# A change to a kernel

A Trainium2 kernel in raw Bass. Each change is traced through the code before it is run; then its result is given, and at the end why.

## The inputs

From the reference program:

~~~python
D_MODEL = 1024
BATCH = 1
SEQ = 512
DEPTH = 1
DEC_BATCH = 8
DEC_SEQ = 16
PAST_LEN = 512
CHUNK = 64
Q_BLOCK = 128
HEAD_DIM = 64
A_HEADS = 8
A_KV_HEADS = 2
A_REP = A_HEADS // A_KV_HEADS
IDX_HEADS = 4
IDX_DIM = 64
TOPK_MAX = 256
B_HEADS = 8
N_BRANCH = 2
ROPE_THETA = 10000.0
N_EXPERTS = 16
N_GROUPS = 4
EXP_PER_GROUP = N_EXPERTS // N_GROUPS
TOP_K = 2
D_EXPERT = 512
RMS_EPS = 1e-6
A_WIDTH = A_HEADS * HEAD_DIM
B_WIDTH = B_HEADS * HEAD_DIM
IN_SIZES = (A_WIDTH, A_KV_HEADS * HEAD_DIM, A_KV_HEADS * HEAD_DIM, IDX_HEADS * IDX_DIM, IDX_DIM,
            IDX_HEADS, B_WIDTH, B_WIDTH, B_WIDTH, N_BRANCH * D_MODEL)
N_IN = sum(IN_SIZES)
kernel_name = "hybrid_dsa_stickbreak_moe_stream_step"
_drawn_inputs = setup_inputs
def setup_inputs(seed: int = 0) -> dict:
    key = jax.random.key(seed)
    ks = jax.random.split(key, 24)
    def nrm(k, shape, scale):
        return jax.random.normal(k, shape, jnp.float32) * scale
    return {
        "x_prompt": nrm(ks[0], (BATCH, SEQ, D_MODEL), 1.0),
        "x_sample": nrm(ks[1], (DEC_BATCH, DEC_SEQ, D_MODEL), 1.0),
        "cache_a_k": nrm(ks[2], (DEPTH, DEC_BATCH, PAST_LEN, A_KV_HEADS, HEAD_DIM), 1.0),
        "cache_a_v": nrm(ks[3], (DEPTH, DEC_BATCH, PAST_LEN, A_KV_HEADS, HEAD_DIM), 1.0),
        "cache_idx_k": nrm(ks[4], (DEPTH, DEC_BATCH, PAST_LEN, IDX_DIM), 1.0),
        "cache_b_k": nrm(ks[5], (DEPTH, DEC_BATCH, PAST_LEN, B_HEADS, HEAD_DIM), 1.0),
        "cache_b_v": nrm(ks[6], (DEPTH, DEC_BATCH, PAST_LEN, B_HEADS, HEAD_DIM), 1.0),
        "c_prompt": nrm(ks[7], (BATCH, D_MODEL), 1.0),
        "c_sample": nrm(ks[8], (DEC_BATCH, D_MODEL), 1.0),
        "norm1_g": 1.0 + nrm(ks[9], (DEPTH, D_MODEL), 0.02),
        "norm2_g": 1.0 + nrm(ks[10], (DEPTH, D_MODEL), 0.02),
        "w_ada": nrm(ks[11], (DEPTH, D_MODEL, 6 * D_MODEL), 0.5 * D_MODEL ** -0.5),
        "b_ada": nrm(ks[12], (DEPTH, 6 * D_MODEL), 0.01),
        "w_in": nrm(ks[13], (DEPTH, D_MODEL, N_IN), D_MODEL ** -0.5),
        "qn_g": 1.0 + nrm(ks[14], (DEPTH, HEAD_DIM), 0.02),
        "kn_g": 1.0 + nrm(ks[15], (DEPTH, HEAD_DIM), 0.02),
        "w_branch_a": nrm(ks[16], (DEPTH, A_WIDTH, D_MODEL), A_WIDTH ** -0.5),
        "w_branch_b": nrm(ks[17], (DEPTH, B_WIDTH, D_MODEL), B_WIDTH ** -0.5),
        "w_out": nrm(ks[18], (DEPTH, D_MODEL, D_MODEL), D_MODEL ** -0.5),
        "w_router": nrm(ks[19], (D_MODEL, N_EXPERTS), D_MODEL ** -0.5),
        "b_router": nrm(ks[20], (N_EXPERTS,), 0.01),
        "w_exp_gate": nrm(ks[21], (DEPTH, N_EXPERTS, D_MODEL, D_EXPERT), D_MODEL ** -0.5),
        "w_exp_up": nrm(ks[22], (DEPTH, N_EXPERTS, D_MODEL, D_EXPERT), D_MODEL ** -0.5),
        "w_exp_down": nrm(ks[23], (DEPTH, N_EXPERTS, D_EXPERT, D_MODEL), D_EXPERT ** -0.5),
    }
def setup_inputs(seed=0):
    import zlib
    import numpy as np
    out = dict(_drawn_inputs(seed))
    spreads = {}
    factors = {'norm1_g': 2.948, 'qn_g': 8.0, 'kn_g': 3.014}
    for name, (base, spread) in spreads.items():
        noise = np.random.default_rng([zlib.crc32(name.encode()), seed]).standard_normal(out[name].shape)
        drawn = base * np.exp(spread * noise) if base else spread * noise
        out[name] = __import__('jax').numpy.asarray(drawn.astype(out[name].dtype))
    for name, factor in factors.items():
        out[name] = (out[name] * factor).astype(out[name].dtype)
    return out
~~~

## The kernel

This version passes the check below. Parts that the changes do not touch are left out, as marked.

~~~python
from contextlib import ExitStack
import numpy as np
import concourse.bass as bass
from concourse import mybir
F32 = mybir.dt.float32
BF16 = mybir.dt.bfloat16
I32 = mybir.dt.int32
U32 = mybir.dt.uint32
ALU = mybir.AluOpType
ACT = mybir.ActivationFunctionType
X = mybir.AxisListType.X
P = 128
# ... lines 13 to 15 left out
DEC_B, DEC_S, PAST = 8, 16, 512
NT = SEQ // P + DEC_B * DEC_S // P
TOK = NT * P
SMP = NT - 1
# ... lines 20 to 24 left out
NE, NG, EPG = 16, 4, 4
# ... lines 26 to 39 left out
UNIT = 64
UNITS = NE + 2 * TOK // UNIT
# ... lines 42 to 47 left out
O_QB = O_F + 5120
O_KB = O_QB + 2560
O_VB = O_KB + 2560
O_VA = O_VB + 2560
O_OA = O_VA + 640
# ... lines 53 to 59 stand in the diff
O_ST = O_MB + 960
O_TMP = O_ST + 180
N_TMP = 9830
MEM = O_TMP + N_TMP
def host_constants():
# ... lines 65 to 68 left out
    own = (i[:, None] // DEC_S) == (i[None, :] // DEC_S)
    own_batch = np.where(own, 0.0, OUT_OF_REACH).astype(np.float32)
    cf = np.zeros((P, NCF), np.float32)
    cf[:, 0:512] = np.concatenate([ident, neg_tri, neg_ones, own_batch], 1)
    cf[:, 512:528] = np.arange(16)
    cf[:, 528:544] = np.arange(16) // EPG
    cf[:, 544:544 + UNITS] = np.arange(UNITS)
# ... lines 76 to 83 stand in the diff
    cf[:, c + UNITS + 1 + P] = i // UNIT
    cb = np.zeros((P, NCB), np.float32)
    cb[:, 0:128] = ident
    cb[:, 128:256] = np.where(i[:, None] < i[None, :], 0.0, -BIG)
    cb[:, 256:384] = np.where((i[None, :] // CHUNK) <= (i[:, None] // CHUNK), 0.0, -BIG)
# ... lines 89 to 100 left out
    return {
        "const_f": cf,
# ... lines 103 to 105 left out
def build(nc, a, o, scratch):
    ctx = ExitStack()
    with ctx:
        def sem(name):
            return ctx.enter_context(nc.semaphore(name))
        mem = ctx.enter_context(nc.sbuf_tensor("mem", [P, MEM], F32))
        ps = ctx.enter_context(nc.psum_tensor("ps", [P, 8 * 512], F32))
        def view(at, n, pat=None, **dims):
            v = mem[:, at:at + n]
            return v if pat is None else v.rearrange(pat, **dims)
        def bview(at, n, pat=None, **dims):
            v = mem[:, at:at + n // 2].bitcast(BF16)
            return v if pat is None else v.rearrange(pat, **dims)
# ... lines 119 to 124 left out
        slab_no = {s: n for n, s in enumerate(slabs)}
# ... lines 126 to 139 left out
        assert O_QB + 2 * SLAB <= O_OA
        x1 = view(O_H, 5120, "p (t n) -> p t n", t=NT)
        ident = view(O_CF, 128)
        neg_tri = view(O_CF + 128, 128)
        neg_ones = view(O_CF + 256, 128)
        own_batch = view(O_CF + 384, 128)
        iota_e = view(O_CF + 512, 16)
        group_e = view(O_CF + 528, 16)
# ... lines 148 to 157 stand in the diff
        before_b = bview(O_CB + 192, 128)
        ones_b = bview(O_CB + 256, 128)
        pick_b = bview(O_CB + 320, 1024, "p (b n) -> p b n", b=DEC_B)
        newmask_b = bview(O_CB + 832, 1024, "p (b n) -> p b n", b=DEC_B)
        mb_at = {1: 0, 2: 128, 3: 320, 4: 576}
        mask_bias = {q: bview(O_MB + mb_at[q], P * (q + 1)) for q in (1, 2, 3)}
        mask_bias[SMP] = bview(O_MB + mb_at[4], SKEYS)
# ... lines 165 to 177 left out
        assert 3 * P + 16 + 2 * KD * NCOND <= 6 * P
        m9 = view(O_OA + 1280 + 16 * P, 12 * P, "p (i n) -> p i n", i=12)
        s9T = view(O_OA + 1280 + 28 * P, KD * 32, "p (k n) -> p k n", k=KD)
        assert 1280 + 28 * P + KD * 32 <= 5120
        ht = [view(O_TMP + 1024 * i, 1024) for i in range(2)]
        c9 = view(O_TMP + 6144, 1024)[0:NCOND]
        s9 = view(O_TMP + 7168, 1024)[0:NCOND]
        NTK = 15 * HD + IH
        tok = view(O_TMP, 5 * NTK, "p (t n) -> p t n", t=NT)
        t0 = O_TMP + 5 * NTK
# ... lines 188 to 192 left out
        score = {q: view(O_TMP + sc_at[q], P * (q + 1)) for q in (1, 2, 3)}
        score[SMP] = view(O_TMP + sc_at[4], SKEYS + SPAD)
        O_IX = O_TMP + 1152 + SKEYS + SPAD
# ... lines 196 to 198 left out
        assert O_IX + 2560 + 5120 <= MEM
        prob = [view(O_TMP + 1024 * i, 640) for i in range(2)]
        probT = [view(O_TMP + 2048 + 1024 * i, 640, "p (c q) -> p c q", q=P) for i in range(2)]
        prob_g = [view(O_TMP + 1024 * i, 1024, "p (g s) -> p g s", g=AKV) for i in range(2)]
        probT_g = [view(O_TMP + 2048 + 1024 * i, 1024, "p (g s) -> p g s", g=AKV) for i in range(2)]
        assert 4096 <= O_IX + 2560 - O_TMP
# ... lines 205 to 209 left out
        ebuf_s = [view(O_TMP + 640 * i, SKEYS) for i in range(2)]
        att_s = [view(O_TMP + 1280 + 640 * i, SKEYS) for i in range(2)]
        esum = [view(O_TMP + 6144 + 384 * i, 384) for i in range(2)]
        zrows = [view(O_TMP + 2560 + SKEYS * i, SKEYS) for i in range(2)]
        ob_rows = [view(O_TMP + 6912 + P * i, P) for i in range(2)]
        kcT = [view(O_F + 2048 * i, 2048, "p (j s) -> p j s", j=NPAIR) for i in range(2)]
        qb_bd = view(O_F + 4096, 1024, "p (b j c) -> p b j c", b=DEC_B, j=NPAIR)
        g1 = {False: view(O_TMP, 1024), True: view(O_TMP + 1024, 1024)}
        bc2 = {False: view(O_TMP + 2048, 2048), True: view(O_TMP + 4096, 2048)}
        g2 = {False: view(O_TMP + 2048, 1024), True: view(O_TMP + 3072, 1024)}
        gated = [view(O_TMP + 6144 + 512 * i, 512) for i in range(2)]
        sg = [[view(O_TMP + 7168 + 640 * i + 320 * j, 320) for j in range(2)] for i in range(2)]
        gb = [[view(O_TMP + 8448 + 640 * i + 320 * j, 320) for j in range(2)] for i in range(2)]
        h2 = [view(O_TMP + 7168 + 1024 * i, 1024) for i in range(2)]
# ... lines 224 to 226 left out
        rt = O_TMP + 4096
        R3 = {}
        for n, name in enumerate("lg aff bi ing bm oh1 oh2 pr sb t1 t2".split()):
# ... lines 230 to 233 left out
        for n, name in enumerate("p q r s m1 u v m2".split()):
# ... lines 235 to 242 left out
        gidx = view(rt, 5); eidx = view(rt + 5, 10, "p (t i) -> p t i", t=NT)
        rmx = view(rt + 15, 5); rsm = view(rt + 20, 5); rrc = view(rt + 25, 5)
        aw = [view(rt + 30 + 5 * i, 5) for i in range(2)]
        den = view(rt + 40, 5); rden = view(rt + 45, 5)
# ... lines 247 to 255 stand in the diff
        sel_b = bview(rt + 290, 80, "p (t e) -> p t e", t=NT)
        found = view(rt + 330, 2 * NT * UNITS, "p (c j) -> p c j", j=UNITS)
        over = view(rt + 330, NE * 9, "p (e k) -> p e k", k=9)
        assert rt + 330 + 2 * NT * UNITS <= O_TMP + 7168
        ids = view(st, 2 * (UNITS + TOK // UNIT + 2), "p (j a) -> p j a", a=2).bitcast(U32)
# ... lines 261 to 263 left out
        unit_w = view(st + 130, UNITS + TOK // UNIT)
        assert 130 + UNITS + TOK // UNIT <= 180
        mw_at = [SLAB * (slab_no[("bra",)] % NSLAB), SLAB * (slab_no[("brb",)] % NSLAB), O_QB, O_QB + SLAB,
                 SLAB * (slab_no[("wo", 0)] % NSLAB), SLAB * (slab_no[("wo", 1)] % NSLAB), O_F, O_QB + 2 * SLAB, O_TMP + N_TMP - SLAB]
        assert O_QB + 3 * SLAB <= 33792 and rt + 330 <= O_TMP + N_TMP - SLAB
        mw = [view(i, SLAB) for i in mw_at]
        hx = view(O_TMP, HALF)
        hxT = view(O_TMP + 512, HALF, "p (c r) -> p c r", r=P)
        sil = [view(O_TMP + 1024 + 128 * i, 128) for i in range(2)]
        hid = [view(O_TMP + 1280 + 128 * i, 128) for i in range(2)]
        hidT = [view(O_TMP + 1536 + 128 * i, 128) for i in range(2)]
        yj = view(33792, HALF)
        ysum = [view(1024 * t, 1024) for t in range(NT)]
        zeros = view(O_TMP + 8470, 1024)
# ... lines 278 to 288 left out
        def out_rows(name, t):
            p_, s_ = rows2[name]
            return s_[0:P, :] if t == SMP else p_[P * t:P * (t + 1), :]
        def by_k(w, c, n, k=KD):
            return w[:, c:c + n].rearrange("(k p) n -> p k n", k=k)
        def slab_moves(s, n):
# ... lines 295 to 318 left out
            return [(v[:, w], a[n_][0, s[1]].rearrange("(c p) h d -> p c (h d)", p=P))
                    for w, n_ in enumerate(("cache_b_k", "cache_b_v"))]
        slab_ld = [sem(f"slab_loaded{i}") for i in range(NSLAB)]
        slab_used = sem("slab_used")
        landed, total = [], [0] * NSLAB
        for n, s in enumerate(slabs):
# ... lines 325 to 327 left out
        def plan(key, slot, own_signal=False):
            place[key] = (slot, used[slot])
            used[slot] += 1
            if not own_signal:
                used_full[slot] += 1
                nfull[key] = used_full[slot]
# ... lines 334 to 397 left out
        for j in range(NPAIR):
            plan(("bO", j), 6 + j % 2, own_signal=True)
        marks["a"] = list(used)
        for b in range(DEC_B):
            plan(("kaT", b), b)
        for u in range(NA + 3):
            if u < NA:
                plan(("L", u), (0, 2)[u % 2])
            if 2 <= u < NA + 2:
                plan(("T", u - 2), 4)
            if u >= 3 and (u - 3 == 0 or a_group(u - 3) != a_group(u - 4)):
                plan(("O", a_group(u - 3)), 6 + a_group(u - 3) % 2, own_signal=True)
        marks["b_sample"] = list(used)
        for i in range(NU, NB):
            for j in range(NPAIR):
                plan(("kcT", i, j), 2 if j % 2 == 0 else 5)
            plan(("bO", 4 + i - NU), 6 + i % 2, own_signal=True)
        marks["m"] = list(used)
        for i in range(16):
            for j in range(4):
                plan(("mg", i, j), 4 * (i % 2) + j)
        marks["o"] = list(used)
        for t in range(NT):
            for n in range(2):
                plan(("wo", t, n), (2 * t + n) % 4)
        for t in range(NT):
            for h in range(2):
                plan(("h2T", t, h), 4 + h)
            plan(("lg", t), 6)
# ... lines 427 to 432 stand in the diff
        def may_fill(key):
            s, k = place[key]
            if k:
                nc.tensor.wait_ge(free[s], k)
            return bank(s)
        def filled(key, ins):
            ins.then_inc(full[place[key][0]], 1)
        def result(eng, key):
            eng.wait_ge(full[place[key][0]], nfull[key])
            return bank(place[key][0])
# ... lines 443 to 446 left out
        (c_ld, cb_ld, c9_ld, rows_ld, m9_st0, m9_st1, rot_ld, rows_st, kb_st0, kb_st1, bc2_ld,
         x1_ld,  h2_st0, h2_st1, g2_ld, entries_ready, out_st,
         ro_st0, ro_st1) = (
            sem(n) for n in "c_ld cb_ld c9_ld rows_ld m9_st0 m9_st1 rot_ld rows_st kb_st0 kb_st1 bc2_ld "
                            "x1_ld h2_st0 h2_st1 g2_ld entries_ready out_st "
                            "ro_st0 ro_st1".split())
# ... lines 453 to 455 left out
        act_did, dve_did, pool_did = sem("act_did"), sem("dve_did"), sem("pool_did")
        (rows_zero, m9_first, modT_ready, hT_act, hT_dve) = (
            sem(n) for n in "rows_zero m9_first modT_ready hT_act hT_dve".split())
        (s9_ready, s9T_ready, m9_raw, m9_ready, h_sums, h_ready, sq_ready, ss10_ready,
         rms10_ready, ro_ready, qibd_ready, relu_used, kbt_ready, vb_ready, mask_ready) = (
            sem(n) for n in "s9_ready s9T_ready m9_raw m9_ready h_sums h_ready sq_ready ss10_ready "
                            "rms10_ready ro_ready qibd_ready relu_used "
                            " kbt_ready vb_ready mask_ready".split())
        (qabd_ready, nmax_ready, exp_ready, prob_ready, pT_act, pT_dve, av_done) = (
            sem(n) for n in " qabd_ready nmax_ready exp_ready prob_ready pT_act pT_dve av_done".split())
        (qbbd_ready, z_full, l_ready, sp_ready, cum_full, att_ready, kcT_act, kcT_dve, bv_done, ob_ready, ob_full,
         zq_full, zq_ready) = (
            sem(n) for n in "qbbd_ready z_full l_ready sp_ready cum_full att_ready kcT_act kcT_dve bv_done ob_ready "
                            "ob_full zq_full zq_ready".split())
        (sg_ready, gb_ready, merged, merge_read, x1_ready, sum2_ready, h2_ready, h2T_ready, e_in, e_out,
# ... lines 471 to 476 stand in the diff
        wr_ld, brb_ld = sem("wr_ld"), sem("brb_ld")
        idx_in_ready, idx_out_ready, hx_ld, x_full, hxT_ready = (
            sem(n) for n in "idx_in_ready idx_out_ready hx_ld x_full hxT_ready".split())
        gate_full, up_full, sil_done, hid_done, hT_full, hidT_done = (
            [sem(f"{n}{i}") for i in range(2)] for n in "gate_full up_full sil_done hid_done hT_full hidT_done".split())
        down_full, yj_ready, y_st = (sem(n) for n in "down_full yj_ready y_st".split())
        held = {e: sem(f"held_{e}") for e in ("act", "dve", "pe", "pool")}
        zeros_ready, zeros_st, y_all = sem("zeros_ready"), sem("zeros_st"), sem("y_all")
        tile_ld = [sem(f"tile_loaded{t}") for t in range(NT)]
# ... lines 486 to 491 left out
            def settle(self):
                self.eng.wait_ge(self.s, self.n)
        def two_banks(sl):
            return ps[:, 512 * sl:512 * sl + 1024].rearrange("p (g n) -> p g n", g=2)
        def bcast(v, shape, axis):
            return v.unsqueeze(axis).broadcast_to(shape)
        def bo_group(i):
            return i // SMP if i < NU else 4 + i - NU
        def pair_block(i):
            return i // SMP, SMP - 1 - i % SMP
# ... lines 502 to 515 left out
        def _(sp):
            sp.dma_start(c9[0:1, :], a["c_prompt"]).then_inc(c9_ld, 16)
            sp.dma_start(c9[1:NCOND, :], a["c_sample"]).then_inc(c9_ld, 16)
            sp.dma_start(view(O_CF, NCF), a["const_f"]).then_inc(c_ld, 16)
            for n_, at in (("b_ada", 0), ("norm1_g", 48), ("norm2_g", 56)):
                row = a[n_].rearrange("a (r n) -> (a r) n", n=P)
                sp.dma_start(rows_t[at:at + row.shape[0]], row).then_inc(rows_ld, 16)
            sp.wait_ge(rows_zero, 1)
            for i, n_ in enumerate(("qn_g", "kn_g")):
                sp.dma_start(rows_t[64 + i:65 + i, 0:HD], a[n_]).then_inc(rows_ld, 16)
            for t in range(NT):
                sp.dma_start(xt[:, t, :], xs if t == SMP else xp[P * t:P * t + P, :]).then_inc(tile_ld[t], 16)
            for n, s in enumerate(slabs):
                if n >= NSLAB:
                    sp.wait_ge(slab_used, n - NSLAB + 1)
                for dst, src in slab_moves(s, n):
                    sp.dma_start(dst, src).then_inc(slab_ld[n % NSLAB], 16)
                if n == NSLAB:
                    sp.dma_start(view(O_CB, NCB // 2), a["const_b"]).then_inc(cb_ld, 16)
                if s == ("brb",):
                    sp.wait_ge(bv_done, NB)
                    sp.wait_ge(rows_st, 160)
                    for g in range(2):
                        sp.dma_start(gx[g], by_k(w_in, COL["gl"] + D * g + 512, 512)).then_inc(gx_ld[g], 16)
            def expert_part(e, w):
                k = 3 * (e % 3) + w
                src = a[("w_exp_gate", "w_exp_up", "w_exp_down")[w]][0, e].rearrange("(k p) n -> p k n", p=P)
                sp.dma_start(mw[k].rearrange("p (k n) -> p k n", k=4 if w == 2 else KD), src).then_inc(w_ld[k], 16)
            sp.wait_ge(merge_read, 1)
# ... lines 545 to 547 left out
            sp.wait_ge(wo_done, 1)
            expert_part(1, 1)
            expert_part(1, 2)
            expert_part(2, 0)
            sp.wait_ge(e_in, 1)
            expert_part(2, 1)
            sp.wait_ge(slots_ready, 1)
# ... lines 555 to 560 stand in the diff
                    sp.wait_ge(part_used, e - 2)
                    expert_part(e, w)
# ... lines 563 to 572 stand in the diff
            g = nc.gpsimd
            pool.dma_start(rot, a["rotary"]).then_inc(rot_ld, 16)
            def second_scale(i):
                m = m9[:, i, :]
                pool.wait_ge(m9_raw, i - 7)
                own(g.tensor_scalar(m, m, 1.0, None, ALU.add))
                own.settle()
                g.tensor_tensor(m, m, g9[:, i - 8, :], ALU.mult).then_inc(m9_ready, 1)
            g.memset(zeros, 0.0).then_inc(zeros_ready, 1)
            for t in range(NT):
# ... lines 583 to 589 left out
                pool.dma_start(out_rows("ak", t), rs_[:, 512:640]).then_inc(ro_st[t % 2], 16)
                pool.dma_start(out_rows("ix", t), rs_[:, 896:960]).then_inc(ro_st[t % 2], 16)
                pool.dma_start(out_rows("av", t), va[:, t, :]).then_inc(rows_st, 16)
            for t in range(NT):
                pool.wait_ge(vb_ready, t + 1)
                pool.dma_start(out_rows("bv", t), vb[:, t, :]).then_inc(rows_st, 16)
            ada_rows(pool, 4, 4, m9_st[1])
            second_scale(8)
            for t in range(NT):
                pool.wait_ge(kbt_ready, t + 1)
                pool.dma_start(out_rows("bk", t), kbt[t % 2]).then_inc(kb_st[t % 2], 16)
# ... lines 601 to 607 left out
            for i in range(16):
                m, h = i // 2, i % 2
                pool.wait_ge(gb_ready, i + 1)
                g.tensor_tensor(mergedT[:, m, 320 * h:320 * h + 320], gb[i % 2][0], gb[i % 2][1],
                                ALU.add).then_inc(merged, 1)
            pool.wait_ge(merge_read, 1)
            pool.dma_start(x1[:, 0:SMP, :], xp.rearrange("(t p) n -> p t n", p=P)).then_inc(x1_ld, 16)
            pool.dma_start(x1[:, SMP, :], xs).then_inc(x1_ld, 16)
            pool.dma_start(brb, a["b_router"].unsqueeze(0).broadcast_to([P, NE])).then_inc(y_st, 16)
            pool.dma_start(wr, a["w_router"].rearrange("(k p) n -> p k n", k=KD)).then_inc(wr_ld, 16)
# ... lines 618 to 623 stand in the diff
            pool.wait_ge(h2_st[0], 48)
            pool.wait_ge(h2_st[1], 32)
            def hold(sm, v):
                pool.wait_ge(sm, v)
                pool.sem_inc(held["pool"], 1)
            def gather(u, n):
                g.tensor_copy(idx_in, ids[:, u, 0:1].rearrange("p j a -> p (j a)")).then_inc(idx_in_ready, 1)
# ... lines 631 to 637 left out
            for e in range(NE):
                n = g.value_load(unit_n[0:1, e:e + 1], min_val=1, max_val=TOK // UNIT)
                at = g.value_load(unit_0[0:1, e:e + 1], min_val=0, max_val=UNITS - 1)
                with pool.Fori(0, n) as i:
                    u = at + i
                    hold(x_full, u + 2)
                    gather(bass.ds(u + 2, 1), u + 3)
                    hold(yj_ready, u + 1)
                    g.tensor_copy(idx_out, ids[:, bass.ds(u, 1), 1:2].rearrange("p j a -> p (j a)")).then_inc(idx_out_ready, 1)
                    hold(idx_out_ready, u + 1)
                    pool.indirect_dma_start(y_halves, bass.IndirectOffsetOnAxis(ap=idx_out, axis=0), yj, None,
                                            compute_op=ALU.add).then_inc(y_st, 16)
# ... lines 650 to 655 stand in the diff
            pool.wait_ge(kb_st[0], 48)
            pool.wait_ge(kb_st[1], 32)
        @block.scalar
        def _(act):
            own = Own(act, act_did)
# ... lines 661 to 664 left out
            def copy_out(key, dst, src=None, scale=1.0):
                r = result(act, key)
                ins = s.activation(dst, r if src is None else src, ACT.Copy, scale=scale)
# ... lines 668 to 671 left out
            def ada(i):
                r = result(act, ("ada", i))
                own(s.activation(m9[:, i, :], r[:, 0:P], ACT.Copy))
# ... lines 675 to 682 left out
            for t in range(NT):
                r = result(act, ("h1T", t, 0))
                read(("h1T", t, 0), s.activation(hT[:, 0:4, P * t:P * t + P],
                                                 r.rearrange("p (k q) -> p k q", k=4), ACT.Copy))
# ... lines 687 to 697 left out
            for t in range(NT):
                r = result(act, ("qa", t))
                read(("qa", t), s.activation(tok[:, t, 0:512], r, ACT.Copy))
            for t in range(NT):
                r = result(act, ("kvq", t))
                own(s.activation(tok[:, t, 512:640], r[:, 0:128], ACT.Copy))
                own(s.activation(va[:, t, :], r[:, 128:256], ACT.Copy))
                read(("kvq", t), s.activation(tok[:, t, 640:896], r[:, 256:512], ACT.Copy))
            ada(4)
            ada(5)
            for t in range(NT):
                r = result(act, ("kiwi", t))
                was_read(act, ("kvq", t))
                read(("kiwi", t), s.activation(tok[:, t, 896:964], r[:, 0:68], ACT.Copy))
# ... lines 712 to 718 left out
            def turned(key):
                if key in TURN_AFTER:
                    t = TURN_AFTER[key]
                    for h in range(2):
                        r = result(act, ("roT", t, h))
                        read(("roT", t, h), s.activation(featT[:, 4 * h:4 * h + 4, P * t:P * t + P],
                                                         r.rearrange("p (k q) -> p k q", k=4), ACT.Copy))
# ... lines 726 to 808 left out
            for i in range(NA + 2):
# ... lines 810 to 827 left out
                if i >= 2 and i % 2 == 0:
# ... lines 829 to 834 left out
                    if u < NP_A:
                        own(s.activation(probT_g[u % 2][:, :, 0:w], two_banks(sl)[:, :, 0:w], ACT.Copy))
                    else:
                        own(s.activation(probT[u % 2].rearrange("p c q -> p (c q)")[:, 0:w],
                                         ps[:, 512 * sl:512 * sl + w], ACT.Copy))
# ... lines 840 to 842 left out
            def b_keys(i):
                for j in (0, 2):
                    r = result(act, ("kcT", i, j))
                    own(s.activation(kcT[i % 2][:, j, :], r, ACT.Copy))
# ... lines 847 to 869 left out
            for t in range(NT + 1):
                if t < NT:
                    act.wait_ge(x1_ready, t + 1)
                    own(s.activation(sq_junk, x1[:, t, :], ACT.Square, accum_out=ssum2[:, t:t + 1]))
                    own.settle()
                    s.activation(rstd2[:, t:t + 1], ssum2[:, t:t + 1], ACT.Sqrt, scale=1.0 / D, bias=eps).then_inc(sum2_ready, 1)
                if t >= 1:
# ... lines 877 to 879 left out
                    for h in range(2):
                        r = result(act, ("h2T", u, h))
                        own(s.activation(h2T[u % 2][:, 4 * h:4 * h + 4, :], r.rearrange("p (k q) -> p k q", k=4), ACT.Copy))
                        own.settle()
                        act.sem_inc(free[place[("h2T", u, h)][0]], 1)
                    act.sem_inc(h2T_ready, 1)
# ... lines 886 to 891 stand in the diff
            for e in range(NE):
                if e == 0:
                    act.wait_ge(jobs_ready, 1)
                n = s.value_load(unit_n[0:1, e:e + 1], min_val=1, max_val=TOK // UNIT)
                at = s.value_load(unit_0[0:1, e:e + 1], min_val=0, max_val=UNITS - 1)
                with act.Fori(0, n) as i:
                    u = at + i
# ... lines 899 to 903 left out
                    s.activation(yj, bank(7), ACT.Copy, scale=unit_w[:, bass.ds(u, 1)]).then_inc(yj_ready, 1)
# ... lines 905 to 907 left out
        def _(dve):
            own = Own(dve, dve_did)
            v = nc.vector
            def step(ins):
                own(ins)
                own.settle()
# ... lines 914 to 923 left out
            own(v.tensor_scalar(gains[:, 0:AH, :], bcast(r[:, P:P + HD], [P, AH, HD], 1), HD ** -0.5, None, ALU.mult))
            own(v.tensor_copy(gains[:, AH:AH + AKV, :], bcast(r[:, P + HD:2 * P], [P, AKV, HD], 1)))
# ... lines 926 to 929 left out
            step(v.reciprocal(rstd, rstd))
            for t in range(NT + 1):
                if t < NT:
                    if t >= 2:
                        result(dve, ("h1T", t - 2, 1))
                    v.tensor_scalar(ht[t % 2], xt[:, t, :], rstd[:, t:t + 1], None, ALU.mult).then_inc(h_ready, 1)
# ... lines 936 to 938 left out
            for half in range(2):
# ... lines 940 to 942 left out
                own(v.scalar_tensor_tensor(modT[:, 1, ks, :], r[:, 1, :, 0:NCOND], 1.0, bcast(norm1T[:, ks], [P, 4, NCOND], 2),
                                           ALU.add, ALU.mult))
# ... lines 945 to 950 left out
                wide = [P, 4, DEC_B, DEC_S]
                step(v.tensor_tensor(hs, hs, bcast(modT[:, 1, ks, 1:NCOND], wide, 3), ALU.mult))
                v.tensor_tensor(hs, hs, bcast(modT[:, 0, ks, 1:NCOND], wide, 3), ALU.add).then_inc(hT_dve, 1)
                for k in (4 * half + 2, 4 * half + 3):
                    v.tensor_scalar(hT[:, k, 0:SEQ], hT[:, k, 0:SEQ], modT[:, 1, k, 0:1], modT[:, 0, k, 0:1], ALU.mult,
                                    ALU.add).then_inc(hT_dve, 1)
            dve.wait_ge(rot_ld, 16)
            for t in range(NT):
                dve.wait_ge(sq_ready, t + 1)
                v.tensor_reduce(ss10[:, t, :], sqb.rearrange("p (h d) -> p h d", d=HD), X, ALU.add).then_inc(ss10_ready, 1)
# ... lines 961 to 1021 left out
            for i in range(NU + 2):
                if i < NU:
# ... lines 1024 to 1027 left out
                    ins = v.scalar_tensor_tensor(e[:, :, 0:w], zpair(i)[:, :, 0:w], 0.0, e[:, :, 0:w], ALU.max, ALU.add)
                    later = e[:, :, P * q:P * q + P]
                    for c in range(q - 2, -1, -1):
                        step(ins)
                        dst = esum_p[i % 2][:, :, P * c:P * c + P]
                        ins = v.tensor_tensor(dst, e[:, :, P * (c + 1):P * (c + 2)], later, ALU.add)
# ... lines 1034 to 1139 left out
            def softplus_sums(i):
# ... lines 1141 to 1145 left out
                for c in range(NC_KEYS - 2, -1, -1):
                    dst = esum[i % 2][:, P * c:P * c + P]
                    ins = v.tensor_tensor(dst, e[:, P * (c + 1):P * (c + 2)], later, ALU.add)
# ... lines 1149 to 1176 left out
            def residual(t):
                for n in range(2):
# ... lines 1179 to 1183 left out
                    step(v.tensor_tensor(xh, xh, gated[n], ALU.add))
                dve.sem_inc(x1_ready, 1)
            def second_norm(t):
                m = bc2[t == SMP]
# ... lines 1188 to 1190 left out
                step(v.reciprocal(rstd2[:, t:t + 1], rstd2[:, t:t + 1]))
# ... lines 1192 to 1194 left out
                for n in range(2):
                    c = slice(512 * n, 512 * n + 512)
                    step(v.scalar_tensor_tensor(h2[t % 2][:, c], x1[:, t, c], rstd2[:, t:t + 1], m[:, 1024 + 512 * n:1536 + 512 * n],
                                                ALU.mult, ALU.mult))
                    v.tensor_tensor(h2[t % 2][:, c], h2[t % 2][:, c], m[:, c], ALU.add).then_inc(h2_ready, 1)
# ... lines 1200 to 1209 left out
            lg, aff, bi, ing, bm, oh1, oh2, pr, sb, t1, t2 = (R3[k] for k in "lg aff bi ing bm oh1 oh2 pr sb t1 t2".split())
            full3 = [P, NT, NE]
            step(v.tensor_reduce(rmx, lg, X, ALU.max))
            own(v.tensor_tensor(lg, lg, bcast(rmx, full3, 2), ALU.subtract))
            own.settle()
            dve.sem_inc(e_in, 1)
            dve.wait_ge(e_out, 100)
            step(v.tensor_reduce(rsm, aff, X, ALU.add))
            step(v.reciprocal(rrc, rsm))
            step(v.tensor_tensor(aff, aff, bcast(rrc, full3, 2), ALU.mult))
            dve.wait_ge(y_st, 16)
            step(v.tensor_tensor(bi, aff, bcast(brb, full3, 1), ALU.add))
# ... lines 1222 to 1231 left out
            step(v.tensor_tensor(gpad[:, :, 0:NG], R4["m1"], R4["m2"], ALU.add))
# ... lines 1233 to 1239 left out
            step(v.tensor_tensor(ing, bcast(group_e, full3, 1), bcast(gidx, full3, 2), ALU.is_equal))
            own(v.tensor_scalar(t1, ing, -1.0, BIG, ALU.add, ALU.mult))
            step(v.tensor_tensor(bm, bi, ing, ALU.mult))
            step(v.tensor_tensor(bm, bm, t1, ALU.add))
# ... lines 1244 to 1248 left out
            own.settle()
            step(v.tensor_copy(eidx, i8b[:, :, 0:2]))
            own(v.tensor_tensor(oh1, bcast(iota_e, full3, 1), bcast(eidx[:, :, 0], full3, 2), ALU.is_equal))
            step(v.tensor_tensor(oh2, bcast(iota_e, full3, 1), bcast(eidx[:, :, 1], full3, 2), ALU.is_equal))
# ... lines 1253 to 1265 stand in the diff
            step(v.tensor_copy(cnt, r[:, 0:NE]))
            wide = [P, NE, 9]
            step(v.tensor_tensor(over, bcast(job_end[:, 0:9], wide, 1), bcast(cnt, wide, 2), ALU.is_lt))
            step(v.tensor_reduce(nt, over, X, ALU.add))
            step(v.tensor_scalar(nt, nt, 1.0, None, ALU.add))
            njobs = nt
            step(v.tensor_tensor_scan(ends[0], njobs, njobs, 0.0, ALU.add, ALU.max))
            end = ends[0]
            step(v.tensor_tensor(base, end, njobs, ALU.subtract))
# ... lines 1275 to 1278 left out
            step(v.tensor_scalar(base, base, float(UNIT), None, ALU.mult))
            r = result(dve, "pre")
            step(v.tensor_tensor(sb, r[:, 0:NT * NE].rearrange("p (t e) -> p t e", t=NT), bcast(base, full3, 1), ALU.add))
            for i, oh in enumerate((oh1, oh2)):
                step(v.tensor_tensor(t2, sb, oh, ALU.mult))
                step(v.tensor_reduce(slotf[:, :, i], t2, X, ALU.add))
            entries, wide = slotf.rearrange("p t i -> p (t i)"), [P, 2 * NT, UNITS]
            step(v.tensor_copy(entry_slot, entries))
# ... lines 1287 to 1306 stand in the diff
            def turn_x():
                v.tensor_copy(hxT, bank(0).rearrange("p (c r) -> p c r", c=4)).then_inc(hxT_ready, 1)
            dve.wait_ge(x_full, 1)
            turn_x()
            for e in range(NE):
                n = v.value_load(unit_n[0:1, e:e + 1], min_val=1, max_val=TOK // UNIT)
                at = v.value_load(unit_0[0:1, e:e + 1], min_val=0, max_val=UNITS - 1)
                with dve.Fori(0, n) as i:
                    u = at + i
                    for c in range(2):
                        hold(sil_done[c], u + 1)
                        hold(up_full[c], u + 1)
                        v.tensor_tensor(hid[c], sil[c], bank(2 + 2 * c, 128), ALU.mult).then_inc(hid_done[c], 1)
                        hold(hT_full[c], u + 1)
                        v.tensor_copy(hidT[c], bank(5)[:, P * c:P * c + P]).then_inc(hidT_done[c], 1)
                    hold(x_full, u + 2)
                    turn_x()
                dve.sem_inc(up_used, 1)
# ... lines 1325 to 1332 stand in the diff
            def slab_wait(s):
                n = slab_no[s]
                pe.wait_ge(slab_ld[n % NSLAB], landed[n])
                return n % NSLAB
            def slot_counts(mark):
                for s_, k_ in enumerate(marks[mark]):
                    if k_:
                        pe.wait_ge(free[s_], k_)
            def turn4(dst, blocks):
                for k, b in enumerate(blocks):
# ... lines 1343 to 1346 left out
            b = may_fill("s9T")
            for k in range(KD):
                last = tr(b[:, NCOND * k:NCOND * (k + 1)], s9[:, P * k:P * (k + 1)], ident[0:NCOND, 0:NCOND])
            filled("s9T", last)
            pe.wait_ge(s9T_ready, 1)
            pe.wait_ge(rows_ld, 80)
            b = may_fill("rows")
            tr(b[:, 0:P], rows_t, ident)
            for i in range(2):
                mm(b[:, P + HD * i:P + HD * i + HD], bcast(ident[:, 64 + i], [P, P], 1), rows_t[:, 0:HD], start=True, stop=True,
                   skip_group_check=True)
                for j in range(4):
                    r_ = 56 + 4 * i + j
                    last = mm(b[32 * j:32 * j + 32, P * (2 + i):P * (3 + i)], bcast(ident[:, r_], [P, 32], 1), rows_t,
                              start=True, stop=True, skip_group_check=True)
            filled("rows", last)
            def ada(i, used=1):
                n = slab_wait(("ada", i))
                b = may_fill(("ada", i))
                for k in range(KD + 1):
                    for j in range(4):
                        w, x_ = ((s9T[:, k, :], slab_k[n][:, k, P * j:P * j + P]) if k < KD else
                                 (bcast(ident[:, 4 * i + j], [P, 32], 1), rows_t))
                        last = mm(b[32 * j:32 * j + 32, 0:P], w, x_, start=(k == 0), stop=(k == KD), skip_group_check=True)
                filled(("ada", i), last)
# ... lines 1372 to 1374 left out
            def turn_mod(half):
                b = may_fill(("modT", half))
# ... lines 1377 to 1379 left out
                filled(("modT", half), last)
            for t in range(NT):
                pe.wait_ge(h_ready, t + 1)
                for h in range(2):
                    b = may_fill(("h1T", t, h))
                    filled(("h1T", t, h), turn4(b, [ht[t % 2][:, P * k:P * k + P] for k in range(4 * h, 4 * h + 4)]))
            def rows(name, w=512, after=None):
                n = slab_wait(("in", name))
                for t in range(NT):
                    b = may_fill((name, t))
                    for k in range(KD):
                        last = mm(b[:, 0:w], hT[:, k, P * t:P * t + P], slab_k[n][:, k, 0:w], start=(k == 0), stop=(k == KD - 1))
                    filled((name, t), last)
# ... lines 1393 to 1681 left out
            def gates(i):
                m, h = i // 2, i % 2
                for j in range(2):
# ... lines 1685 to 1689 left out
                    b = may_fill(("mg", i, j))
                    for k in range(KD):
                        last = mm(b[:, 0:320], w[:, k, P * (m % 4):P * (m % 4) + P], hT[:, k, 320 * h:320 * h + 320],
                                  start=(k == 0), stop=(k == KD - 1))
                    filled(("mg", i, j), last)
            def branches(i):
                m, h = i // 2, i % 2
                for j, (s_, rows_of) in enumerate(((("bra",), oaT), (("brb",), obT))):
                    if i == 0:
                        slab_wait(s_)
                    b = may_fill(("mg", i, 2 + j))
                    for k in range(4):
                        last = mm(b[:, 0:320], slab_4[slab_no[s_] % NSLAB][:, k, P * m:P * m + P],
                                  rows_of[:, k, 320 * h:320 * h + 320], start=(k == 0), stop=(k == 3))
                    filled(("mg", i, 2 + j), last)
# ... lines 1705 to 1717 left out
            def turn_h2(t):
                for h in range(2):
                    pe.wait_ge(h2_ready, 2 * t + h + 1)
                    b = may_fill(("h2T", t, h))
                    filled(("h2T", t, h), turn4(b, [h2[t % 2][:, P * k:P * k + P] for k in range(4 * h, 4 * h + 4)]))
            def router_logits(t):
                pe.wait_ge(h2T_ready, t + 1)
                b = may_fill(("lg", t))
                for k in range(KD):
                    last = mm(b[:, 0:NE], h2T[t % 2][:, k, :], wr[:, k, :], start=(k == 0), stop=(k == KD - 1))
                filled(("lg", t), last)
            for t in range(NT + 1):
                for n_, sn in enumerate((n0, n1)):
                    if t < NT:
                        b = may_fill(("wo", t, n_))
                        for k in range(KD):
                            last = mm(b, mergedT[:, k, P * t:P * t + P], slab_k[sn][:, k, :], start=(k == 0), stop=(k == KD - 1))
                        filled(("wo", t, n_), last)
# ... lines 1736 to 1745 left out
            b = may_fill("pre")
            mm(b[:, 0:NT * NE], before_b, sel_b, start=True, stop=False, skip_group_check=True)
            for t in range(NT - 1):
                k = NT - 1 - t
                last = mm(b[:, NE * (t + 1):NT * NE].rearrange("p (t e) -> p t e", e=NE), ones_b,
                          bcast(sel_b[:, t, :], [P, k, NE], 1), start=False, stop=(t == NT - 2), skip_group_check=True)
            filled("pre", last)
            b = may_fill("cnt")
            for t in range(NT):
                last = mm(b[:, 0:NE], ones_b, sel_b[:, t, :], start=(t == 0), stop=(t == NT - 1))
            filled("cnt", last)
# ... lines 1757 to 1765 stand in the diff
                pe.wait_ge(sm, val)
                pe.sem_inc(held["pe"], 1)
            def turn_x():
                turn4(bank(0), [hx[:, P * c:P * c + P] for c in range(4)]).then_inc(x_full, 1)
            def project(w, b, c, done):
                for k in range(KD):
                    x_ = hxT[:, k % 4, UNIT * (k // 4):UNIT * (k // 4) + UNIT]
                    for h in range(2):
                        last = mm(b[UNIT * h:UNIT * h + UNIT, 0:P], x_, w[:, k, 256 * h + P * c:256 * h + P * c + P],
# ... lines 1775 to 1778 left out
            def down(w, c):
                for h in range(2):
                    for n in range(2):
                        last = mm(bank(7)[UNIT * n:UNIT * n + UNIT, :], hidT[c][:, UNIT * h:UNIT * h + UNIT],
# ... lines 1783 to 1787 left out
            for e in range(NE):
                n = nc.tensor.value_load(unit_n[0:1, e:e + 1], min_val=1, max_val=TOK // UNIT)
                at = nc.tensor.value_load(unit_0[0:1, e:e + 1], min_val=0, max_val=UNITS - 1)
# ... lines 1791 to 1793 left out
                with pe.Fori(0, n) as i:
                    u = at + i
# ... lines 1796 to 1820 left out
def kernel(**inputs):
# ... lines 1822 to 1831 left out
    outs = [nc.dram_tensor(f"out_{i}", s, F32, kind="ExternalOutput").ap() for i, s in enumerate(shapes)]
# ... lines 1833 to 1837 left out
~~~

## The check

Each version is built for the chip and then run in the instruction-level simulator with its race detector on. The run must end, and the outputs must be finite and agree with the reference within bounds. A version can fail by a data race, a semaphore race, a deadlock, NaN or inf, wrong values, a read of memory that it has not written, or a refusal by the build. The simulator fills memory that was never written with NaN and refuses most reads of bytes that still belong to an earlier tile.

## Change 1, to the kernel above

~~~diff
--- before.py
+++ after.py
@@ -53,7 +53,7 @@
 O_OB = O_OA + 2560
 O_H = O_OB + 2560
 O_CF = O_H + 5120
-NCF = 5 * 128 + 16 + 16 + 2 * UNITS + 2 * NT + 4
+NCF = 5 * 128 + 16 + 16 + 2 * UNITS + 4 * NT + 4
 O_CB = O_CF + NCF
 NCB = 5 * 128 + 2 * 8 * 128
 O_MB = O_CB + NCB // 2
@@ -76,8 +76,9 @@
     cf[:, 544 + UNITS] = EPS
     c = 545 + UNITS
     token = np.repeat(np.arange(TOK).reshape(NT, P).T, 2, axis=1)
-    cf[:, c:c + 2 * NT] = 2 * token
-    c += 2 * NT
+    cf[:, c:c + 2 * NT] = 128 * (token // 64)
+    cf[:, c + 2 * NT:c + 4 * NT] = 2 * (token % 64)
+    c += 4 * NT
     cf[:, c:c + UNITS] = UNIT * (1 + np.arange(UNITS))
     cf[:, c + UNITS] = 2 * (TOK + i % UNIT)
     cf[:, c + UNITS + 1:c + UNITS + 1 + P] = np.arange(P) % UNIT
@@ -148,10 +149,11 @@
         iota_j = view(O_CF + 544, UNITS)
         eps = view(O_CF + 544 + UNITS, 1)
         at = O_CF + 545 + UNITS
-        entry_token = view(at, 2 * NT)
-        job_end, spare_row = view(at + 2 * NT, UNITS), view(at + 2 * NT + UNITS, 1)
-        iota_p = view(at + 2 * NT + UNITS + 1, P)
-        row_half = view(at + 2 * NT + UNITS + 1 + P, 1)
+        entry_part = [view(at + 2 * NT * i, 2 * NT) for i in range(2)]
+        at += 4 * NT
+        job_end, spare_row = view(at, UNITS), view(at + UNITS, 1)
+        iota_p = view(at + UNITS + 1, P)
+        row_half = view(at + UNITS + 1 + P, 1)
         ident_b = bview(O_CB, 128)
         later_b = bview(O_CB + 64, 128)
         chunk_b = bview(O_CB + 128, 128)
@@ -247,9 +249,12 @@
         ew = view(rt + 50, 10, "p (t i) -> p t i", t=NT)
         slotf = view(rt + 60, 10, "p (t i) -> p t i", t=NT)
         entry_job, entry_pos, entry_slot = (view(rt + i, 10).bitcast(I32) for i in (70, 250, 260))
-        at_pos = view(O_TMP, 10 * P, "p (c q) -> p c q", q=P)
-        in_job = view(O_TMP + 7168, 10 * 3 * UNITS, "p (c a j) -> p c a j", a=3, j=UNITS)
-        dest = view(O_TMP + 1280, UNITS)
+        at_pos = view(O_CB, 10 * P, "p (c q) -> p c q", q=P)
+        at_pos_b = bview(O_TMP + 7168, 10 * P, "p (c q) -> p c q", q=P)
+        in_job = bview(O_TMP + 7168 + 5 * P, 10 * 3 * UNITS, "p (c a j) -> p c a j", a=3, j=UNITS)
+        in_job_w = view(O_TMP + 7168 + 5 * P + 15 * UNITS, 10 * UNITS, "p (c j) -> p c j", j=UNITS)
+        assert 7168 + 5 * P + 25 * UNITS <= N_TMP
+        dest, slot_token = view(O_TMP + 1280, UNITS), view(O_TMP + 1280 + UNITS, UNITS)
         cnt = view(rt + 80, 16); nt = view(rt + 96, 16)
         ends = [view(rt + 128 + 16 * i, 16) for i in range(2)]; base = view(rt + 160, 16)
         brb = view(st, 16)
@@ -427,6 +432,7 @@
         plan("pre", 7)
         plan("cnt", 0)
         plan("slots", 1)
+        plan("slot_w", 2)
         marks["e"] = list(used)
         full = [sem(f"psum_full{i}") for i in range(8)]
         free = [sem(f"psum_free{i}") for i in range(8)]
@@ -471,6 +477,8 @@
          sel_ready, jobs_ready, slots_ready, wo_done) = (
             sem(n) for n in "sg_ready gb_ready merged merge_read x1_ready sum2_ready h2_ready h2T_ready e_in "
                             "e_out sel_ready jobs_ready slots_ready wo_done".split())
+        weights_ready, at_pos_ready, unit_w_ready = (sem(n) for n in "weights_ready at_pos_ready unit_w_ready".split())
+        x1_st = sem("x1_st")
         gx_ld = [sem(f"gate_half_loaded{g}") for g in range(2)]
         w_ld = [sem(f"expert_part_loaded{i}") for i in range(9)]
         gate_used, up_used, down_used = sem("gate_used"), sem("up_used"), sem("down_used")
@@ -555,6 +563,7 @@
             sp.wait_ge(h2_st[0], 48)
             sp.wait_ge(h2_st[1], 32)
             sp.wait_ge(hx_ld, 16)
+            sp.wait_ge(unit_w_ready, 1)
             expert_part(2, 2)
             for e in range(3, NE):
                 for w, part_used in enumerate((gate_used, up_used, down_used)):
@@ -563,10 +572,6 @@
             sp.wait_ge(y_all, 1)
             for t in range(NT):
                 sp.dma_start(ysum[t], yd[P * t:P * t + P, :]).then_inc(tile_ld[t], 16)
-            for t in range(NT):
-                sp.wait_ge(e_out, 100 + t + 1)
-                sp.dma_start(out_rows("y", t), ysum[t]).then_inc(out_st, 16)
-            sp.wait_ge(out_st, 16 * NT)
         @block.gpsimd
         def _(pool):
             own = Own(pool, pool_did)
@@ -618,6 +623,7 @@
             for t in range(NT):
                 pool.wait_ge(h2_ready, 2 * t + 2)
                 pool.dma_start(h2d[P * t:P * t + P, :], h2[t % 2]).then_inc(h2_st[t % 2], 16)
+                pool.dma_start(out_rows("y", t), x1[:, t, :]).then_inc(x1_st, 16)
             pool.wait_ge(h2_ready, 2 * NT)
             spread(pool, g2, 5120, 1024, g2_ld)
             pool.wait_ge(slots_ready, 1)
@@ -650,6 +656,11 @@
             hold(y_st, (at + n) * 16 + 16)
             hold(hx_ld, (at + n) * 16 + 32)
             pool.sem_inc(y_all, 1)
+            pool.wait_ge(x1_st, 16 * NT)
+            for t in range(NT):
+                pool.wait_ge(e_out, 100 + t + 1)
+                pool.dma_start(out_rows("y", t), ysum[t], accum_op=ALU.add).then_inc(out_st, 16)
+            pool.wait_ge(out_st, 16 * NT)
             pool.wait_ge(rows_st, 160)
             pool.wait_ge(ro_st[0], 96)
             pool.wait_ge(ro_st[1], 64)
@@ -886,6 +897,9 @@
             load_exp_and_ln()
             act.wait_ge(e_in, 1)
             s.activation(R3["aff"], R3["lg"], ACT.Exp).then_inc(e_out, 100)
+            act.wait_ge(entries_ready, 1)
+            s.activation(at_pos, at_pos_b, ACT.Copy).then_inc(at_pos_ready, 1)
+            act.wait_ge(unit_w_ready, 1)
             def hold(sm, val):
                 act.wait_ge(sm, val)
                 act.sem_inc(held["act"], 1)
@@ -1253,13 +1267,6 @@
             own(v.tensor_tensor(sel_b, oh1, oh2, ALU.add))
             own.settle()
             dve.sem_inc(sel_ready, 1)
-            for i, oh in enumerate((oh1, oh2)):
-                step(v.tensor_tensor(t2, aff, oh, ALU.mult))
-                step(v.tensor_reduce(aw[i], t2, X, ALU.add))
-            step(v.tensor_tensor(den, aw[0], aw[1], ALU.add))
-            step(v.reciprocal(rden, den))
-            for i in range(2):
-                own(v.tensor_tensor(ew[:, :, i], aw[i], rden, ALU.mult))
             dve.wait_ge(h2_st[0], 48)
             dve.wait_ge(h2_st[1], 32)
             r = result(dve, "cnt")
@@ -1287,20 +1294,33 @@
             own(v.tensor_scalar(entry_job, entry_slot, UNIT.bit_length() - 1, None, ALU.logical_shift_right))
             step(v.tensor_scalar(entry_pos, entry_slot, UNIT - 1, None, ALU.bitwise_and))
             step(v.tensor_tensor(in_job[:, :, 2, :], bcast(iota_j, wide, 1), bcast(entry_job, wide, 2), ALU.is_equal))
-            own(v.tensor_tensor(in_job[:, :, 0, :], in_job[:, :, 2, :], bcast(entry_token, wide, 2), ALU.mult))
-            own(v.tensor_tensor(in_job[:, :, 1, :], in_job[:, :, 2, :], bcast(ew.rearrange("p t i -> p (t i)"), wide, 2), ALU.mult))
-            own(v.tensor_tensor(at_pos, bcast(iota_p, [P, 2 * NT, P], 1), bcast(entry_pos, [P, 2 * NT, P], 2), ALU.is_equal))
+            for i in range(2):
+                own(v.tensor_tensor(in_job[:, :, i, :], in_job[:, :, 2, :], bcast(entry_part[i], wide, 2), ALU.mult))
+            own(v.tensor_tensor(at_pos_b, bcast(iota_p, [P, 2 * NT, P], 1), bcast(entry_pos, [P, 2 * NT, P], 2), ALU.is_equal))
             own.settle()
             dve.sem_inc(entries_ready, 1)
             r = result(dve, "slots")[:, 0:3 * UNITS].rearrange("p (a j) -> p a j", a=3)
             own(v.memset(ids[:, UNITS:UNITS + 2, :], 0))
-            own(v.tensor_copy(unit_w[:, 0:UNITS], r[:, 1, :]))
-            own(v.tensor_scalar(ids[:, 0:UNITS, 0], r[:, 0, :], row_half, None, ALU.add))
+            step(v.tensor_copy(slot_token, r[:, 0, :]))
+            step(v.tensor_tensor(slot_token, slot_token, r[:, 1, :], ALU.add))
+            own(v.tensor_scalar(ids[:, 0:UNITS, 0], slot_token, row_half, None, ALU.add))
             own(v.tensor_scalar(dest, r[:, 2, :], -1.0, None, ALU.add))
             own.settle()
-            step(v.scalar_tensor_tensor(dest, dest, spare_row, r[:, 0, :], ALU.mult, ALU.subtract))
+            step(v.scalar_tensor_tensor(dest, dest, spare_row, slot_token, ALU.mult, ALU.subtract))
             step(v.tensor_scalar(ids[:, 0:UNITS, 1], dest, -1.0, row_half, ALU.mult, ALU.add))
             dve.sem_inc(slots_ready, 1)
+            for i, oh in enumerate((oh1, oh2)):
+                step(v.tensor_tensor(t2, aff, oh, ALU.mult))
+                step(v.tensor_reduce(aw[i], t2, X, ALU.add))
+            step(v.tensor_tensor(den, aw[0], aw[1], ALU.add))
+            step(v.reciprocal(rden, den))
+            for i in range(2):
+                own(v.tensor_tensor(ew[:, :, i], aw[i], rden, ALU.mult))
+            own(v.tensor_tensor(in_job_w, in_job[:, :, 2, :], bcast(ew.rearrange("p t i -> p (t i)"), wide, 2), ALU.mult))
+            own.settle()
+            dve.sem_inc(weights_ready, 1)
+            r = result(dve, "slot_w")
+            v.tensor_copy(unit_w[:, 0:UNITS], r[:, 0:UNITS]).then_inc(unit_w_ready, 1)
             def hold(sm, val):
                 dve.wait_ge(sm, val)
                 dve.sem_inc(held["dve"], 1)
@@ -1325,8 +1345,7 @@
             for t in range(NT):
                 dve.wait_ge(tile_ld[t], 32)
                 c = ysum[t]
-                step(v.tensor_tensor(c, c, g2[t == SMP], ALU.mult))
-                v.tensor_tensor(c, c, x1[:, t, :], ALU.add).then_inc(e_out, 1)
+                v.tensor_tensor(c, c, g2[t == SMP], ALU.mult).then_inc(e_out, 1)
         @block.tensor
         def _(pe):
             mm, tr = nc.tensor.matmul, nc.tensor.transpose
@@ -1757,9 +1776,15 @@
             pe.wait_ge(entries_ready, 1)
             b = may_fill("slots")
             for c in range(2 * NT):
-                last = mm(b[:, 0:3 * UNITS], at_pos[:, c, :], in_job[:, c].rearrange("p a j -> p (a j)"),
+                last = mm(b[:, 0:3 * UNITS], at_pos_b[:, c, :], in_job[:, c].rearrange("p a j -> p (a j)"),
                           start=(c == 0), stop=(c == 2 * NT - 1))
             filled("slots", last)
+            pe.wait_ge(weights_ready, 1)
+            pe.wait_ge(at_pos_ready, 1)
+            b = may_fill("slot_w")
+            for c in range(2 * NT):
+                last = mm(b[:, 0:UNITS], at_pos[:, c, :], in_job_w[:, c], start=(c == 0), stop=(c == 2 * NT - 1))
+            filled("slot_w", last)
             pe.wait_ge(slots_ready, 1)
             pe.wait_ge(jobs_ready, 1)
             def hold(sm, val):
~~~

### Trace

1. Hunks in order.
- `NCF` grows by `2 * NT` words; the constant `2 * token` is split into `128 * (token // 64)` and `2 * (token % 64)`; views `entry_part`, `job_end`, `spare_row`, `iota_p`, `row_half` shift.
- `at_pos` moves to `O_CB` (fp32); new bf16 `at_pos_b` and `in_job`, fp32 `in_job_w` at `O_TMP + 7168`; new `slot_token`.
- `plan("slot_w", 2)`; semaphores `weights_ready`, `at_pos_ready`, `unit_w_ready`, `x1_st`.
- SP: waits `unit_w_ready` before `expert_part(2, 2)`; the y stores leave SP.
- Pool: stores `x1` into the y outputs, later adds `ysum` with `accum_op=ALU.add`.
- ACT: copies `at_pos_b` to `at_pos`; waits `unit_w_ready`.
- DVE: weight block moves behind `slots_ready`; `unit_w` comes from bank 2; the final `+ x1` goes.
- PE: "slots" matmul in bf16; new fp32 "slot_w" matmul.

2. Constants. NT = 5, TOK = 640, UNITS = 16 + 20 = 36. Host side: c = 581, parts at 581..590 and 591..600, `job_end` from 601, spare at 637, `iota_p` 638..765, `row_half` at 766. Kernel side: `at` = 581, then 601, the same offsets. `NCF` = 640 + 32 + 72 + 24 = 768 covers 767 words. The parts sum to `2 * token`: token 639 gives 1152 + 126 = 1278. The first part is 128 times 0..9, the second at most 126; both are exact in bf16, and each slot receives at most one entry, so the bf16 matmul gives exact integers in fp32 PSUM.

3. Layout of the new buffers, relative to `O_TMP`. `at_pos_b` holds 1280 bf16 = words 7168..7808. `in_job` holds 1080 bf16 = 7808..8348, and `5 * P + 15 * UNITS` = 1180 puts `in_job_w` at 8348..8708. The assert reads 8708 <= 9830. Does this overwrite `h2` (7168..9216) while it is read? The DVE waits `h2_st[0] >= 48` and `h2_st[1] >= 32` before it, and `result(dve, "cnt")` follows every `turn_h2` transpose on the PE. `mw[8]` sits at `O_TMP + N_TMP - SLAB`; with SLAB = 2048 (512 x 512 x 2 fp32 words over 128 partitions would be 4096; either size reaches into this range) it overlaps `in_job_w`. Computing it: an expert part is 1024 x 512 fp32 = 4096 words per partition, so `mw[8]` is 5734..9830. `sp.wait_ge(unit_w_ready, 1)` holds that load until the DVE copied bank 2, which follows the ACT copy, both matmul groups and the weight block. That also covers `t2`, `aff` and `in_job_w`.

4. `at_pos` on `O_CB`: 1280 words, while `NCB // 2` = 2688 / 2 = 1344, so it stays short of `O_MB`. It destroys `ident_b`, `later_b`, `chunk_b`, `before_b`, `ones_b`, `pick_b` and most of `newmask_b`. Are the last readers ordered? The "pre" and "cnt" matmuls read `before_b` and `ones_b`; the DVE passes `result(dve, "cnt")` and `result(dve, "pre")` before `dve.sem_inc(entries_ready, 1)`, and ACT waits `entries_ready >= 1`. The Trainium skill, "TensorE: Matmul & The Clock Gate", states that matmuls complete in program order, so earlier attention readers are covered too. In the expert loop `turn4` works on fp32 `hx`, which calls for the fp32 `ident` in `O_CF`; the hidden-transpose lines are left out, and `hid` is an fp32 view as well.

5. Bank 2 for "slot_w". `may_fill` waits `free[2] >= k` with k the earlier uses, ending in ("wo", 1, 0) and ("wo", 3, 0); `nfull` is one above the last full count. The key is planned before `marks["e"]`, so `marks["e"][2]` now counts it, and the DVE copy increments `unit_w_ready`, not `free[2]`. Would `slot_counts("e")` hang? The printed reads of "pre", "cnt" and "slots" carry no `free` increment either and are counted in the same mark, and no call with "e" stands between `filled("slots", last)` and the expert loop's `hold`; lines 1783 to 1787 and 1791 to 1793 are left out. On the printed lines nothing waits on that count.

6. Bank 2 in the expert loop. The DVE reads `bank(2 + 2 * c, 128)` as the up projection, so the PE writes bank 2 again for u = 0, c = 0. Is that write ordered after the copy into `unit_w`? The copy has no `own.settle()`; the next DVE instruction is `turn_x`, whose completion raises `hxT_ready`, and the PE needs `hxT` before any projection. So the chain is: copy issued, later DVE copy completes, PE writes. The Trainium skill, "PSUM — Partial Sum Buffer", gives the VectorE queue as strict FIFO and demands a semaphore guard per bank. There is a second chain: ACT waits `unit_w_ready >= 1` before any `sil_done`, but `sil_done` follows the gate and does not clearly precede the first up matmul. The first write into bank 2 therefore leans on `hxT_ready` and DVE order; this is a possible conflict, with the PE's waits left out.

7. Scratch reuse at `O_TMP`. `dest` 1280..1316 and `slot_token` 1316..1352 alias `hid[0]` (1280..1408), written by the DVE later; their last reader is a `step`. `hx` at 0..512 no longer holds `at_pos`. `g2` at 2048..4096 is apart from `rt` = 4096. The moved block reads `aff`, `oh1`, `oh2` and writes `t2`, `aw`, `ew` after `slots_ready`. `expert_part(2, 1)` loads `O_QB + 2 * SLAB`, bounded by 33792, and is issued after `e_in` as before; it does not touch `rt`. Inside the block `ew` is written with `own` and read by the very next `own(v.tensor_tensor(in_job_w, ..., bcast(ew...)))` with no settle between:
`own(v.tensor_tensor(ew[:, :, i], aw[i], rden, ALU.mult))` twice, then the read, then `own.settle()`.
Before the change many `step` calls lay between the `ew` writes and their read. Everywhere else a dependent DVE pair uses `step`, which shows that `own` alone counts and does not wait; `settle` is the printed `wait_ge`. The Trainium skill, "VectorE: DVE Perf Modes", warns that the drain does not make a same-engine read-after-write safe and that a semaphore is needed. The write of `ew[:, :, 1]` directly precedes its reader, over 5 elements per partition. Nothing orders them, on every schedule.

8. Slot ids. `step(tensor_copy(slot_token, r[:, 0, :]))` and the add take one PSUM input each and settle; the following `own` readers settle before `dest` is reused. `r[:, 1, :]` now is the second token part, as intended.

9. Output stores. `x1[:, t, :]` is stored after `h2_ready >= 2t + 2`, which follows `residual(t)`. `pool.wait_ge(x1_st, 80)` precedes the accumulating DMAs, issued from the Pool queue, with `e_out >= 101 .. 105` per tile and `out_st >= 80` at the end. Is `x1` overwritten before its stores land? It lies at `O_H`; `yj` at 33792 and the expert slabs end below it, since the old code read `x1` last. The `out_st` waits moved with the stores.

10. No cycle appears: PE waits `weights_ready` and `at_pos_ready`, which depend only on "slots" and `entries_ready`; the DVE then waits "slot_w"; SP and ACT wait on that.

11. Weighing. Constants, space, operand types and counts hold. The unguarded read of `ew` in step 7 is certain and comes before the possible bank 2 conflict of step 6. The race detector should stop the run at the `in_job_w` multiply with a data race.

Verdict before the run: it fails with a data race (chance of passing: 10 in 100).

### Result

The version failed with a data race.

~~~text
RaceCondition: Single-core race (core 0)
READ(mem) without proper synchronization with prior op WRITE(mem) which is DVE instruction #665, but this READ is only synchronized with DVE instructions through #664.
Prior Instruction I-5095 : DVE TensorTensor wait:S[dve_did]>=587 out=[dt.float32@mem_set+48702:[[53146, 128], [2, 5]]] in=[dt.float32@mem_set+48682:[[53146, 128], [1, 5]], dt.float32@mem_set+48697:[[53146, 128], [1, 5]]] op=AluOpType.mult  update:S[dve_did]++1
Current Instruction I-5097 : DVE TensorTensor out=[dt.float32@mem_set+51664:[[53146, 128], [1, 360]]] in=[dt.bfloat16@mem_set+102320:[[106292, 128], [108, 10], [1, 36]], dt.float32@mem_set+48702:[[53146, 128], [1, 10], [0, 36]]] op=AluOpType.mult  update:S[dve_did]++1
~~~

## Trying a fix

Step 7 found this fault. Prior I-5095, DVE #665, is the `ew[:, :, 0]` write at 48702; reader I-5097 writes `in_job_w` and is ordered only through #664. The `ew[:, :, 1]` write between them is equally open. One settle before the reader must cover both writes.

~~~diff
--- before.py
+++ after.py
@@ -1317,4 +1317,5 @@
             for i in range(2):
                 own(v.tensor_tensor(ew[:, :, i], aw[i], rden, ALU.mult))
+            own.settle()
             own(v.tensor_tensor(in_job_w, in_job[:, :, 2, :], bcast(ew.rearrange("p t i -> p (t i)"), wide, 2), ALU.mult))
             own.settle()
~~~

The settle waits for the count that includes both `ew` multiplies, so the `in_job_w` multiply reads finished values. It waits only on earlier DVE work, adds no increment and uses no space, so it closes no cycle. The remaining risk is a second race that the stop hid, chiefly on bank 2 between the copy into `unit_w` and the first up projection. The later `hxT_ready` increment likely orders that pair. Chance of passing: 86 in 100.

The patched version passed the check.

The pass confirms the cause and step 7. The patch cures the fault: one wait covers both `ew` writes, and the change stays whole. It gives up only the overlap of those writes with the multiply, which needs both anyway. The run does not show that the bank 2 order named in the forecast holds on hardware, since the patched version was not run on a chip.

## Why change 1 failed

The deciding rule comes from the Trainium skill, "VectorE: DVE Perf Modes": a same-engine read-after-write on the Vector engine, with no explicit drain between the two, needs a semaphore. That page says one intervening DVE op removed the staleness in its measurements, while the checker also flags a write two instructions back and is stricter there. In the earlier kernel the settle in `step(v.tensor_copy(cnt, r[:, 0:NE]))` protected these writes.

The trace in hindsight. Step 7 decided it and found the cause; it stressed `ew[:, :, 1]`, while the message names the write of `ew[:, :, 0]`. Step 3 first says "with SLAB = 2048"; the value is 4096, as it recomputes. Step 7's "`rt` = 4096" is only the first value of `rt`: by the message's addresses the `rt` of `ew` is 48652, which is `O_TMP + 5336`, so left-out lines move it on; `g2` ends below either. Step 7's "nothing orders them" holds for `ew`. Its "Everywhere else a dependent DVE pair uses `step`" is too wide: the write of `dest` from `r[:, 2, :]` uses `own` with a separate `own.settle()` before its reader, which orders the pair just as well.

The patched version still has the bank 2 reuse of step 6, and the detector did not object there; nothing follows for the chip. Its pass also settles step 5's doubt: `free[2]` causes no hang. Steps 4, 5 and 6 rested on left-out lines, and step 9's "since the old code read `x1` last" rested on the old code rather than a bound. Its "the expert slabs end below it" is false for `mw[8]`, which lies in the `O_TMP` area, above `x1` and clear of it.

To carry over. When a block of Vector instructions is moved next to the instruction that consumes its result, check that a semaphore wait still stands between the last write and that read. The wait that covered it before may have belonged to code that stayed behind.
